# A change to a kernel

A Trainium2 kernel in Tile. Each change is traced through the code before it is run; then its result is given, and at the end why.

## The inputs

From the reference program:

~~~python
D_MODEL = 1024
BATCH = 1
SEQ = 1024
DEPTH = 1
CHUNK = 64
N_PAST_CHUNKS = 8
BAND = (N_PAST_CHUNKS + 1) * CHUNK
ATT_HEADS = 8
ATT_HEAD_DIM = 64
ATT_WIDTH = ATT_HEADS * ATT_HEAD_DIM
MAX_REL = 256
N_REL = 2 * MAX_REL + 1
DN_HEADS = 4
DN_HEAD_DIM = 128
DN_WIDTH = DN_HEADS * DN_HEAD_DIM
CONV_K = 4
D_FF = 4 * D_MODEL
EPS = 1e-6
SPLITS = [ATT_WIDTH, 2 * ATT_WIDTH, 3 * ATT_WIDTH,
          3 * ATT_WIDTH + 3 * DN_WIDTH,
          3 * ATT_WIDTH + 4 * DN_WIDTH,
          3 * ATT_WIDTH + 4 * DN_WIDTH + DN_HEADS]
IN_COLS = 3 * ATT_WIDTH + 4 * DN_WIDTH + 2 * DN_HEADS
kernel_name = "hymba_chunkattn_gdn_hybrid"
_drawn_inputs = setup_inputs
def setup_inputs(seed: int = 0) -> dict:
    key = jax.random.key(seed)
    ks = jax.random.split(key, 16)
    f32 = jnp.float32
    def nrm(k, shape, s):
        return jax.random.normal(k, shape, f32) * s
    x = nrm(ks[0], (BATCH, SEQ, D_MODEL), 1.0)
    mix_norm_gain = 1.0 + nrm(ks[1], (DEPTH, D_MODEL), 0.05)
    w_in = nrm(ks[2], (DEPTH, D_MODEL, IN_COLS), D_MODEL ** -0.5)
    att_q_gain = 1.0 + nrm(ks[3], (DEPTH, ATT_HEAD_DIM), 0.05)
    att_k_gain = 1.0 + nrm(ks[4], (DEPTH, ATT_HEAD_DIM), 0.05)
    rel_bias = nrm(ks[5], (DEPTH, ATT_HEADS, N_REL), 0.2)
    att_out_gain = 1.0 + nrm(ks[6], (DEPTH, ATT_WIDTH), 0.05)
    dn_conv_w = nrm(ks[7], (DEPTH, CONV_K, 3 * DN_WIDTH), CONV_K ** -0.5)
    dn_a_log = jnp.log(jax.random.uniform(ks[8], (DEPTH, DN_HEADS), f32, 1.0, 16.0))
    dt = jnp.exp(jax.random.uniform(ks[9], (DEPTH, DN_HEADS), f32,
                                    float(np.log(1e-3)), float(np.log(1e-1))))
    dn_dt_bias = dt + jnp.log(-jnp.expm1(-dt))
    dn_out_gain = 1.0 + nrm(ks[10], (DEPTH, DN_HEAD_DIM), 0.05)
    w_out = nrm(ks[11], (DEPTH, D_MODEL, D_MODEL), D_MODEL ** -0.5)
    ffn_norm_gain = 1.0 + nrm(ks[12], (DEPTH, D_MODEL), 0.05)
    w_ff1 = nrm(ks[13], (DEPTH, D_MODEL, D_FF), D_MODEL ** -0.5)
    w_ff2 = nrm(ks[14], (DEPTH, D_FF, D_MODEL), D_FF ** -0.5)
    return {"x": x, "mix_norm_gain": mix_norm_gain, "w_in": w_in,
            "att_q_gain": att_q_gain, "att_k_gain": att_k_gain, "rel_bias": rel_bias,
            "att_out_gain": att_out_gain, "dn_conv_w": dn_conv_w, "dn_a_log": dn_a_log,
            "dn_dt_bias": dn_dt_bias, "dn_out_gain": dn_out_gain, "w_out": w_out,
            "ffn_norm_gain": ffn_norm_gain, "w_ff1": w_ff1, "w_ff2": w_ff2}
def setup_inputs(seed=0):
    import zlib
    import numpy as np
    out = dict(_drawn_inputs(seed))
    spreads = {}
    factors = {'dn_out_gain': 2.783, 'att_k_gain': 2.688}
    for name, (base, spread) in spreads.items():
        noise = np.random.default_rng([zlib.crc32(name.encode()), seed]).standard_normal(out[name].shape)
        drawn = base * np.exp(spread * noise) if base else spread * noise
        out[name] = __import__('jax').numpy.asarray(drawn.astype(out[name].dtype))
    for name, factor in factors.items():
        out[name] = (out[name] * factor).astype(out[name].dtype)
    return out
~~~

## The kernel

This version passes the check below. Parts that the changes do not touch are left out, as marked.

~~~python
from contextlib import ExitStack
import concourse.bass as bass
import concourse.tile as tile
from concourse import bass_utils, mybir
from concourse.masks import make_identity
from concourse._compat import with_exitstack
F32 = mybir.dt.float32
F32R = mybir.dt.float32r
AF = mybir.ActivationFunctionType
ALU = mybir.AluOpType
AX = mybir.AxisListType
P = 128
SEQ = 1024
DM = 1024
NKT = DM // P
NT = SEQ // P
TH = 512
TPH = TH // P
ATT_H = 8
ATT_D = 64
MAX_REL = 256
DN_H = 4
CONV_K = 4
DFF = 4 * DM
FB = 512
EPS = 1e-6
NEG = -1.0e30
AQ, AK, AV = 0, 512, 1024
# ... lines 29 to 35 stand in the diff
    ctx: ExitStack,
    tc: tile.TileContext,
    x: bass.AP,
    mix_gain: bass.AP,
    w_in: bass.AP,
    q_gain: bass.AP,
    k_gain: bass.AP,
    bias_win: bass.AP,
    att_gain: bass.AP,
    conv_w: bass.AP,
# ... lines 46 to 53 left out
):
    nc = tc.nc
    PS = bass.MemoryType.PSUM
    cpool = ctx.enter_context(tc.tile_pool(name="cpool", bufs=1))
    wpool = ctx.enter_context(tc.tile_pool(name="wpool", bufs=N_W))
    pages = ctx.enter_context(tc.tile_pool(name="pages", bufs=N_PAGES))
    spool = ctx.enter_context(tc.tile_pool(name="spool", bufs=24))
    dram = ctx.enter_context(tc.tile_pool(name="dram", bufs=1, space=bass.MemoryType.DRAM))
    ps_a = ctx.enter_context(tc.tile_pool(name="ps_a", bufs=3, space=PS))
    ps_t = ctx.enter_context(tc.tile_pool(name="ps_t", bufs=2, space=PS))
    ps_o = ctx.enter_context(tc.tile_pool(name="ps_o", bufs=1, space=PS))
# ... lines 65 to 70 stand in the diff
        return pool.tile([P, 512], F32, tag="bk", name=name)
    def b4(ap):
        return ap.rearrange("p (a b) -> p a b", a=4)
    ident = cpool.tile([P, P], F32, name="ident")
    make_identity(nc, ident)
    tri_u = cpool.tile([P, P], F32, name="tri_u")
    tri_l = cpool.tile([P, P], F32, name="tri_l")
    tri_s = cpool.tile([P, P], F32, name="tri_s")
    ones = cpool.tile([P, P], F32, name="ones")
    nc.gpsimd.memset(ones, 1.0)
    for t, pat, cm, base in ((tri_u, 1, -1, 0), (tri_l, -1, 1, 0), (tri_s, -1, 1, -1)):
# ... lines 82 to 85 left out
    tri_ur = cpool.tile([P, P], F32R, name="tri_ur")
    tri_sr = cpool.tile([P, P], F32R, name="tri_sr")
    nc.vector.tensor_copy(tri_ur, tri_u)
    nc.vector.tensor_copy(tri_sr, tri_s)
    mhalf = cpool.tile([P, 16], F32, name="mhalf")
    nc.gpsimd.memset(mhalf, -0.5)
    def rsqrt(ss, n, scale, eps, name):
        v = small(name + "_v", n)
        nc.gpsimd.tensor_scalar(v, ss, scale, eps, ALU.mult, ALU.add)
# ... lines 95 to 97 left out
        nc.gpsimd.tensor_tensor(t, y, y, ALU.mult)
        nc.gpsimd.tensor_tensor(t, t, v, ALU.mult)
        nc.gpsimd.tensor_scalar(t, t, -0.5, 1.5, ALU.mult, ALU.add)
        r = small(name + "_r", n)
        nc.gpsimd.tensor_tensor(r, y, t, ALU.mult)
        return r
    def split(src, hi, lo, hi_eng, lo_eng):
        if hi_eng is nc.scalar:
            nc.scalar.copy(hi, src)
        else:
            hi_eng.tensor_copy(hi, src)
        lo_eng.tensor_tensor(lo, src, hi.bitcast(F32), ALU.subtract)
    lo_turn = [0]
    def load_w(src, name):
        raw = wpool.tile([P, 512], F32, tag="wr", name=name + "_r", bufs=3)
        nc.sync.dma_start(out=raw, in_=src)
        hi = wpool.tile([P, 512], F32R, tag="wh", name=name + "_h")
        lo = wpool.tile([P, 512], F32R, tag="wl", name=name + "_l")
        lo_turn[0] += 1
        split(raw, hi, lo, nc.scalar, nc.gpsimd if lo_turn[0] % 2 else nc.vector)
        return hi, lo
    def mm3(ps, terms):
        n = 3 * len(terms)
        i = 0
        for (ah, al), (bh, bl) in terms:
            for a, b in ((ah, bh), (ah, bl), (al, bh)):
                nc.tensor.matmul(ps, a, b, start=(i == 0), stop=(i == n - 1))
                i += 1
    def norm_t(xp, gain, dst, col, name):
        ss = small(name + "_ss", 2)
        for j in range(2):
            sq = page(f"{name}_sq{j}")
            nc.scalar.activation(sq, xp[j], AF.Square, accum_out=ss[:, j:j + 1])
        st = small(name + "_st", 1)
        nc.gpsimd.tensor_tensor(st, ss[:, 0:1], ss[:, 1:2], ALU.add)
        r = rsqrt(st, 1, 1.0 / DM, EPS, name)
        for j in range(2):
            xs = page(f"{name}_xs{j}")
            nc.vector.scalar_tensor_tensor(xs, xp[j], r, gain[j], ALU.mult, ALU.mult)
            tp = bank(ps_t, f"{name}_tp{j}")
            for i in range(4):
                nc.tensor.transpose(tp[:, i * P:(i + 1) * P], xs[:, i * P:(i + 1) * P], ident)
            for i in range(4):
                hi, lo = dst[4 * j + i]
# ... lines 142 to 151 stand in the diff
        return t
    mgain = row_gain(mix_gain, "mgain")
    gq = row_load(q_gain, ATT_D, "gq")
    gk = row_load(k_gain, ATT_D, "gk")
    gqk = cpool.tile([P, ATT_D], F32, name="gqk")
    nc.vector.scalar_tensor_tensor(gqk, gq, ATT_D ** -0.5, gk, ALU.mult, ALU.mult)
    again = row_load(att_gain, 512, "again")
    dtb = row_load(dt_bias, DN_H, "dtb")
    nea = row_load(a_log, DN_H, "nea")
    nc.scalar.activation(nea, nea, AF.Exp)
    nc.vector.tensor_scalar(nea, nea, -1.0, None, ALU.mult)
    cw = cpool.tile([P, 12, CONV_K], F32, name="cw")
    nc.sync.dma_start(out=cw, in_=conv_w)
    nc.vector.tensor_scalar(cw, cw, 0.5, None, ALU.mult)
    dng = cpool.tile([P, 1], F32, name="dng")
    nc.sync.dma_start(out=dng, in_=dn_gain)
    tails = cpool.tile([P, 12, 3], F32, name="tails")
    nc.gpsimd.memset(tails, 0.0)
    wab = cpool.tile([P, NKT, 8], F32, name="wab")
# ... lines 171 to 199 stand in the diff
    def proj_T(u, w, ct, name):
        ps = bank(ps_a, name)
        s = slice(ct * P, (ct + 1) * P)
        mm3(ps, [((w[k][0][:, s], w[k][1][:, s]), u[k]) for k in range(NKT)])
        return ps
    def proj_N(u, w, t, name):
        ps = bank(ps_a, name)
# ... lines 207 to 223 stand in the diff
            if hf == 0:
                nc.gpsimd.tensor_copy(tails[:, i, :], raw[:, 512:515])
            y = page(n + "_y")
            nc.vector.tensor_scalar(y, raw[:, 0:512], cw[:, i, 0:1], None, ALU.mult)
# ... lines 228 to 248 stand in the diff
        for t in range(TPH):
            s = slice(t * P, (t + 1) * P)
            for k in range(NKT):
                for i in range(2):
                    nc.tensor.matmul(ps[:, t * 16:(t + 1) * 16], u[k][i][:, s], wab2[:, k, :],
                                     start=(k == 0 and i == 0), stop=(k == NKT - 1 and i == 1))
        pv = ps[:, 0:64].rearrange("p (t c) -> p t c", c=16)
        lo = small(f"ablo{hf}", 16).rearrange("p (t c) -> p t c", c=4)
        hi = small(f"abhi{hf}", 16).rearrange("p (t c) -> p t c", c=4)
        a = small(f"a{hf}", 16)
# ... lines 259 to 261 left out
        nc.scalar.copy(lo, pv[:, :, 8:12])
        nc.vector.tensor_tensor(a3, pv[:, :, 0:4], lo, ALU.add)
        nc.scalar.copy(hi, pv[:, :, 12:16])
        nc.vector.tensor_tensor(b3, pv[:, :, 4:8], hi, ALU.add)
        nc.vector.tensor_tensor(a3, a3, dtb.unsqueeze(1).broadcast_to([P, 4, 4]), ALU.add)
        m = small(f"am{hf}", 16)
        nc.scalar.activation(m, a, AF.Abs)
        nc.scalar.activation(m, m, AF.Exp, scale=-1.0)
        nc.scalar.activation(m, m, AF.Ln, bias=1.0)
        g = small(f"gd{hf}", 16)
        nc.vector.scalar_tensor_tensor(g, a, 0.0, m, ALU.max, ALU.add)
        g3 = g.rearrange("p (t c) -> p t c", c=4)
        nc.vector.tensor_tensor(g3, g3, nea.unsqueeze(1).broadcast_to([P, 4, 4]), ALU.mult)
        beta = cpool.tile([P, 16], F32, name=f"beta{hf}")
        e = small(f"be{hf}", 16)
        nc.scalar.activation(e, b, AF.Exp, scale=-1.0)
        nc.vector.tensor_scalar(e, e, 1.0, None, ALU.add)
        nc.vector.reciprocal(beta, e)
        dps = bank(ps_o, f"dec{hf}")
        for i, m_ in enumerate((tri_u, tri_s, ones)):
            nc.tensor.matmul(dps[:, i * 16:(i + 1) * 16], m_, g, start=True, stop=True)
        edec = cpool.tile([P, 3, 16], F32, name=f"edec{hf}")
        nc.scalar.activation(edec.rearrange("p a b -> p (a b)"), dps[:, 0:48], AF.Exp)
        nbe = cpool.tile([P, 16], F32, name=f"nbe{hf}")
        nc.vector.scalar_tensor_tensor(nbe, beta, -1.0, edec[:, 0, :], ALU.mult, ALU.mult)
        gh = cpool.tile([P, 16], F32R, name=f"gh{hf}")
        gl = cpool.tile([P, 16], F32, name=f"gl{hf}")
# ... lines 289 to 297 stand in the diff
                ps = proj_N(u, w, t, n + "_ps")
                if kind == "v":
                    vs = page(n + "_s")
                    nc.scalar.copy(vs, ps)
                    nc.sync.dma_start(out=v_dr[tt], in_=vs)
                    continue
                sq = page(n + "_sq")
                nc.scalar.activation(sq, ps, AF.Square)
                ss = small(n + "_ss", 8)
                nc.vector.tensor_reduce(ss, sq.rearrange("p (h d) -> p h d", d=ATT_D), AX.X, ALU.add)
                r = rsqrt(ss, 8, 1.0 / ATT_D, EPS, n)
                qn = page(n + "_n")
                q3 = qn.rearrange("p (h d) -> p h d", d=ATT_D)
                nc.vector.tensor_tensor(
                    q3, ps.rearrange("p (h d) -> p h d", d=ATT_D),
                    r.unsqueeze(2).broadcast_to([P, 8, ATT_D]), ALU.mult)
                if kind == "q":
                    nc.gpsimd.tensor_tensor(
                        q3, q3, gqk.unsqueeze(1).broadcast_to([P, 8, ATT_D]), ALU.mult)
                tp = bank(ps_t, n + "_tp")
                for i in range(4):
# ... lines 319 to 345 stand in the diff
                kps = tp
            nr = cpool.tile([P, 8], F32, name=n + "_nr")
            nc.gpsimd.tensor_copy(nr, rsqrt(ssk, 8, 1.0, EPS, n))
# ... lines 349 to 405 stand in the diff
            nc.vector.tensor_tensor(
# ... lines 407 to 421 stand in the diff
                nc.sync.dma_start(
# ... lines 423 to 441 stand in the diff
            nc.tensor.transpose(tp[0:64, h * 64:h * 64 + 64], Y4[0:64, h, 0:64], ident[0:64, 0:64])
        x1 = page(n + "_x1")
# ... lines 444 to 477 stand in the diff
                nc.vector.scalar_tensor_tensor(
# ... lines 479 to 508 stand in the diff
            nc.vector.tensor_reduce(ss, b4(sq), AX.X, ALU.add)
            qs = small(n + "_qs", 4)
            nc.gpsimd.tensor_scalar(qs, pr["nr"][:, 4:8], P ** -0.5, None, ALU.mult)
            q2 = small(n + "_q2", 4)
            nc.gpsimd.tensor_tensor(q2, qs, qs, ALU.mult)
# ... lines 514 to 554 stand in the diff
            w = nk * P
            sums = small(n + "_sum", 16)
            po = bank(ps_o, n + "_o")
            m1 = small(n + "_m1", 8).rearrange("p (e i) -> p e i", e=2)
            nm = small(n + "_nm", 8).rearrange("p (e i) -> p e i", e=2)
            sd = [bank(ps_a, f"{n}_sd{e}") for e in range(2)]
            for pp in range(4):
                ps_ = slice(pp * P, (pp + 1) * P)
                for e in range(2):
                    es = slice(64 * e, 64 * e + 64)
                    nc.tensor.matmul(sd[e][:, ps_], qT[es, ps_], kT[t][es, ps_], start=True, stop=True)
            s2 = [page(f"{n}_s2{e}") for e in range(2)]
            for e in range(2):
                nc.vector.tensor_tensor(s2[e], sd[e], bias2[e], ALU.add)
                nc.vector.tensor_reduce(nm[:, e, :], b4(s2[e]), AX.X, ALU.max, negate=True)
            s1 = {}
            for pp in range(4):
                ps_ = slice(pp * P, (pp + 1) * P)
                if nk:
                    bk = [bank(ps_a, f"{n}_s1{pp}{e}") for e in range(2)]
                    for j in range(nk):
                        for e in range(2):
                            es = slice(64 * e, 64 * e + 64)
                            nc.tensor.matmul(bk[e][:, j * P:(j + 1) * P], qT[es, ps_],
                                             kT[k0 + j][es, ps_], start=True, stop=True)
                    for e in range(2):
                        h = 2 * pp + e
                        sp = page(f"{n}_sp{h}")
                        nc.vector.tensor_tensor_reduce(
                            sp[:, 0:w], bk[e][:, 0:w], bias1[h][:, 512 - w:512],
                            1.0, -3.0e38, ALU.add, ALU.max, m1[:, e, pp:pp + 1])
                        s1[h] = sp
                    nc.vector.scalar_tensor_tensor(nm[:, :, pp], m1[:, :, pp], -1.0, nm[:, :, pp],
                                                   ALU.mult, ALU.min)
                for e in range(2):
                    h = 2 * pp + e
                    nc.scalar.activation(s2[e][:, ps_], s2[e][:, ps_], AF.Exp, bias=nm[:, e, pp:pp + 1],
                                         accum_out=sums[:, 8 + h:9 + h])
                    if nk:
                        nc.scalar.activation(s1[h][:, 0:w], s1[h][:, 0:w], AF.Exp,
                                             bias=nm[:, e, pp:pp + 1], accum_out=sums[:, h:h + 1])
            pd = []
            for e in range(2):
                tp = bank(ps_t, f"{n}_tpd{e}")
                for i in range(4):
                    hs = slice(i * P, (i + 1) * P)
                    nc.tensor.transpose(tp[:, hs], s2[e][:, hs], ident)
                d = page(f"{n}_pd{e}")
                nc.scalar.copy(d, tp)
                pd.append(d)
            for h in range(ATT_H):
                hd = slice(64 * h, 64 * h + 64)
                if nk:
                    tp = bank(ps_t, f"{n}_tps{h}")
                    for j in range(nk):
                        js = slice(j * P, (j + 1) * P)
                        nc.tensor.transpose(tp[:, js], s1[h][:, js], ident)
                    pt = page(f"{n}_pt{h}")
                    nc.vector.tensor_copy(pt[:, 0:w], tp[:, 0:w])
                    for j in range(nk):
                        nc.tensor.matmul(po[:, hd], pt[:, j * P:(j + 1) * P], vt[k0 + j][:, hd],
                                         start=(j == 0), stop=False)
                nc.tensor.matmul(po[:, hd], pd[h % 2][:, (h // 2) * P:(h // 2 + 1) * P], vt[t][:, hd],
                                 start=(nk == 0), stop=True)
            tot = small(n + "_tot", 8)
            if nk:
                nc.vector.tensor_tensor(tot, sums[:, 0:8], sums[:, 8:16], ALU.add)
# ... lines 622 to 624 left out
            o = page(n + "_on")
            nc.vector.tensor_tensor(o.rearrange("p (h d) -> p h d", d=ATT_D),
                                    po.rearrange("p (h d) -> p h d", d=ATT_D),
                                    tot.unsqueeze(2).broadcast_to([P, 8, ATT_D]), ALU.mult)
            sq = page(n + "_osq")
            ss = small(n + "_oss", 1)
            nc.scalar.activation(sq, o, AF.Square, accum_out=ss)
            r = rsqrt(ss, 1, 1.0 / 512, EPS, n)
            on = page(n + "_onn")
            nc.vector.scalar_tensor_tensor(on, o, r, again, ALU.mult, ALU.mult)
# ... lines 635 to 666 stand in the diff
        nb = DFF // FB
        for b in range(nb):
            w1 = [load_w(w_ff1[k * P:(k + 1) * P, b * FB:(b + 1) * FB], f"w1_{b}_{k}")
                  for k in range(NKT)]
            f = [[None] * 4 for _ in range(2)]
            for hf in range(2):
                for ft in range(4):
                    n = f"f{b}{hf}{ft}"
# ... lines 675 to 681 stand in the diff
                    lo = page(n + "_l", F32R)
                    split(r, hi, lo, nc.scalar, nc.vector)
                    f[hf][ft] = (hi, lo)
            for j in range(2):
                w2 = [load_w(w_ff2[b * FB + k * P:b * FB + (k + 1) * P, j * 512:(j + 1) * 512],
                             f"w2_{b}_{j}_{k}") for k in range(4)]
                for t in range(NT):
                    ps = bank(ps_a, f"fo{b}{j}{t}")
                    s = slice((t % 4) * P, (t % 4 + 1) * P)
                    terms = []
                    for k in range(4):
                        hi, lo = f[t // 4][k]
                        terms.append(((hi[:, s], lo[:, s]), w2[k]))
                    mm3(ps, terms)
                    nc.vector.tensor_tensor(hres[t][j], hres[t][j], ps, ALU.add)
                    if b == nb - 1:
                        nc.sync.dma_start(out=out[0, t * P:(t + 1) * P, j * 512:(j + 1) * 512],
                                          in_=hres[t][j])
    def delta_half(hf, u):
        dk = delta_proj(hf, u, DK, 4, "dk")
        dq = delta_proj(hf, u, DQ, 0, "dq")
        ab = ab_proj(hf, u)
        dv = delta_proj(hf, u, DV, 8, "dv")
        gate = gate_proj(hf, u)
        return dk, dq, dv, gate, ab
    def delta_rest(hf, dk, dq, dv, gate, ab):
# ... lines 708 to 722 stand in the diff
        "dn_conv_w", "dn_a_log", "dn_dt_bias", "dn_out_gain", "w_out", "ffn_norm_gain",
        "w_ff1", "w_ff2"]
_OUTS = [((1, 1024, 1024), "float32")]
def _layout(name, a):
    import numpy as np
    if name in ("w_in", "w_out", "w_ff1", "w_ff2"):
        return a[0]
    if name == "rel_bias":
        pos = np.minimum(512 + np.arange(P)[:, None] - np.arange(WIN)[None, :], MAX_REL) + MAX_REL
        return a[0][:, pos]
# ... lines 733 to 737 left out
def kernel(**inputs):
# ... lines 739 to 745 left out
    for name in _INS:
        a = _np.ascontiguousarray(_layout(name, _np.asarray(inputs[name])))
        arrays[f"in_{name}_dram"] = a
        args.append(nc.dram_tensor(f"in_{name}_dram", a.shape, _mybir.dt.from_np(a.dtype), kind="ExternalInput").ap())
    for i, (shape, dtype) in enumerate(_OUTS):
        dt = _mybir.dt.from_np(_np.dtype(dtype))
        args.append(nc.dram_tensor(f"out_{i}_dram", shape, dt, kind="ExternalOutput").ap())
# ... lines 753 to 757 left out
~~~

## The check

Each version is built for the chip and then run in the instruction-level simulator with its race detector on. The run must end, and the outputs must be finite and agree with the reference within bounds. A version can fail by a data race, a semaphore race, a deadlock, NaN or inf, wrong values, a read of memory that it has not written, or a refusal by the build. The simulator fills memory that was never written with NaN and refuses most reads of bytes that still belong to an earlier tile. Tile gives a tile its slot at its first write; tiles of one tag take their slots in the order in which the code first writes them, while other ready work may be reordered; a deadlock over slots is found when the kernel is built.

## Change 1, to the kernel above

~~~diff
--- before.py
+++ after.py
@@ -29,7 +29,7 @@
 DQ, DK, DV = 1536, 2048, 2560
 DG, DAB = 3072, 3584
 WIN = 640
-N_PAGES = 67
+N_PAGES = 46
 N_W = 10
 @with_exitstack
 def hymba_kernel(
@@ -65,6 +65,8 @@
     ps_d = ctx.enter_context(tc.tile_pool(name="ps_d", bufs=2, space=PS))
     def page(name, dt=F32, shape=(P, 512)):
         return pages.tile(list(shape), dt, tag="pg", name=name)
+    def upage(name, dt=F32):
+        return pages.tile([P, 512], dt, tag="u", name=name, bufs=16)
     def small(name, n=16):
         return spool.tile([P, 16], F32, tag="sm", name=name)[:, 0:n]
     def bank(pool, name):
@@ -142,10 +144,14 @@
                 s = slice(i * P, (i + 1) * P)
                 split(tp[:, s], hi[:, col:col + P], lo[:, col:col + P], nc.scalar, nc.vector)
     def row_gain(src, name):
-        g = [page(f"{name}{j}") for j in range(2)]
-        for j in range(2):
-            nc.sync.dma_start(out=g[j], in_=src[:, j * 512:(j + 1) * 512].partition_broadcast(P))
-        return g
+        g = cpool.tile([P, DM], F32, tag="rgain", name=name)
+        nc.sync.dma_start(out=g, in_=src.partition_broadcast(P))
+        return [g[:, 0:512], g[:, 512:1024]]
+    def load_x(t, name):
+        xt = pages.tile([P, DM], F32, tag="x", name=name, bufs=3)
+        with tc.high_priority():
+            nc.sync.dma_start(out=xt, in_=x[0, t * P:(t + 1) * P, :])
+        return [xt[:, 0:512], xt[:, 512:1024]]
     def row_load(src, w, name):
         t = cpool.tile([P, w], F32, name=name)
         nc.sync.dma_start(out=t, in_=src.partition_broadcast(P))
@@ -171,29 +177,19 @@
     nc.sync.dma_start(out=wab, in_=w_in[:, DAB:DAB + 8].rearrange("(k p) c -> p k c", p=P))
     wab2 = cpool.tile([P, NKT, 16], F32R, name="wab2")
     split(wab, wab2[:, :, 0:8], wab2[:, :, 8:16], nc.scalar, nc.vector)
-    xbd = [page(f"xbd{i}").rearrange("p (a b) -> p a b", a=4) for i in range(2)]
-    ybd = [page(f"ybd{i}").rearrange("p (a b) -> p a b", a=4) for i in range(2)]
-    c1 = [page(f"c1{i}").rearrange("p (a b) -> p a b", a=4) for i in range(2)]
-    for t in xbd + ybd + c1:
-        nc.gpsimd.memset(t, 0.0)
     state = [page(f"state{i}").rearrange("p (a b) -> p a b", a=4) for i in range(2)]
     nc.gpsimd.memset(state[0], 0.0)
     q_dr = dram.tile([NT, P, 512], F32, name="q_dr")
     v_dr = dram.tile([NT, P, 512], F32, name="v_dr")
-    a_dr = dram.tile([2, 64, 1024], F32, name="a_dr")
+    k_dr = dram.tile([NT, P, 512], F32, name="k_dr")
+    a_dr = dram.tile([2, 4, P, 512], F32, name="a_dr")
     x_dr = dram.tile([2, 64, 1024], F32, name="x_dr")
     y_dr = dram.tile([2, 64, 1024], F32, name="y_dr")
-    kT = [None] * NT
     mix = [[None, None] for _ in range(NT)]
-    bT = [None] * NT
     def make_u(hf):
-        u = [(page(f"uh{hf}_{k}", F32R), page(f"ul{hf}_{k}", F32R)) for k in range(NKT)]
+        u = [(upage(f"uh{hf}_{k}", F32R), upage(f"ul{hf}_{k}", F32R)) for k in range(NKT)]
         for t in range(TPH):
-            r0 = hf * TH + t * P
-            xp = [page(f"x{hf}{t}{j}") for j in range(2)]
-            for j in range(2):
-                nc.sync.dma_start(out=xp[j], in_=x[0, r0:r0 + P, j * 512:(j + 1) * 512])
-            norm_t(xp, mgain, u, t * P, f"u{hf}{t}")
+            norm_t(load_x(hf * TPH + t, f"x{hf}{t}"), mgain, u, t * P, f"u{hf}{t}")
         return u
     def load_block(col, name):
         return [load_w(w_in[k * P:(k + 1) * P, col:col + 512], f"{name}_{k}") for k in range(NKT)]
@@ -207,17 +203,20 @@
         s = slice(t * P, (t + 1) * P)
         mm3(ps, [((u[k][0][:, s], u[k][1][:, s]), w[k]) for k in range(NKT)])
         return ps
-    def silu2(y, dst, name):
+    def silu2(y, dst, ct, name):
         th = page(name + "_th")
         nc.scalar.activation(th, y, AF.Tanh)
-        nc.vector.scalar_tensor_tensor(dst, th, 1.0, y, ALU.add, ALU.mult)
+        for c in range(4):
+            s = slice(c * P, (c + 1) * P)
+            nc.vector.scalar_tensor_tensor(dst[c][:, ct * P:(ct + 1) * P], th[:, s], 1.0, y[:, s],
+                                           ALU.add, ALU.mult)
     def delta_proj(hf, u, col, base, name):
         w = load_block(col, f"w{name}{hf}")
-        res = []
+        res = [page(f"{name}{hf}c{c}") for c in range(4)]
         for ct in range(4):
             n = f"{name}{hf}{ct}"
             ps = proj_T(u, w, ct, n + "_ps")
-            raw = pages.tile([P, 515], F32, tag="raw", name=n + "_raw", bufs=3)
+            raw = pages.tile([P, 515], F32, tag="raw", name=n + "_raw", bufs=2)
             i = base + ct
             nc.gpsimd.tensor_copy(raw[:, 0:3], tails[:, i, :])
             nc.scalar.copy(raw[:, 3:515], ps)
@@ -228,21 +227,17 @@
             for j in range(1, CONV_K):
                 nc.vector.scalar_tensor_tensor(
                     y, raw[:, j:j + 512], cw[:, i, j:j + 1], y, ALU.mult, ALU.add)
-            d = page(n)
-            silu2(y, d, n)
-            res.append(d)
+            silu2(y, res, ct, n)
         return res
     def gate_proj(hf, u):
         w = load_block(DG, f"wg{hf}")
-        res = []
+        res = [page(f"g{hf}c{c}") for c in range(4)]
         for ct in range(4):
             n = f"g{hf}{ct}"
             ps = proj_T(u, w, ct, n + "_ps")
             y = page(n + "_y")
             nc.scalar.mul(y, ps, 0.5)
-            d = page(n)
-            silu2(y, d, n)
-            res.append(d)
+            silu2(y, res, ct, n)
         return res
     def ab_proj(hf, u):
         ps = bank(ps_o, f"ab{hf}")
@@ -289,9 +284,11 @@
         nc.vector.tensor_copy(gh, g)
         nc.vector.tensor_tensor(gl, g, gh.bitcast(F32), ALU.subtract)
         return dict(beta=beta, edec=edec, nbe=nbe, gh=gh.bitcast(F32), gl=gl)
-    def att_proj(hf, u, order):
+    def att_proj(hf, u, order, keep):
         for col, kind in order:
-            w = load_block(col, f"wa{kind}{hf}")
+            w = keep.pop(kind, None) or load_block(col, f"wa{kind}{hf}")
+            if hf == 0 and kind == order[-1][1]:
+                keep[kind] = w
             for t in range(TPH):
                 tt = hf * TPH + t
                 n = f"a{kind}{tt}"
@@ -319,27 +316,41 @@
                     nc.tensor.transpose(tp[:, i * P:(i + 1) * P], qn[:, i * P:(i + 1) * P], ident)
                 tT = page(n + "_T")
                 nc.scalar.copy(tT, tp)
-                if kind == "q":
-                    nc.sync.dma_start(out=q_dr[tt], in_=tT)
-                else:
-                    kT[tt] = tT
+                nc.sync.dma_start(out=(q_dr if kind == "q" else k_dr)[tt], in_=tT)
     def bc_mask(m):
         return m.unsqueeze(1).broadcast_to([P, 4, P])
     def bc_row(s):
         return s.unsqueeze(2).broadcast_to([P, 4, P])
+    def four(ps, lhs, rhs):
+        for h in range(4):
+            hs = slice(h * P, (h + 1) * P)
+            nc.tensor.matmul(ps[:, hs], lhs(h, hs), rhs(h, hs), start=True, stop=True)
+    def four_t(ps, src):
+        for h in range(4):
+            hs = slice(h * P, (h + 1) * P)
+            nc.tensor.transpose(ps[:, hs], src[:, hs], ident)
+    def decay(n, ab, h4, msk, lhs, eng):
+        g1 = page(n + "g1", F32R)
+        g2 = page(n + "g2", F32R)
+        eng.tensor_tensor(b4(g1), bc_mask(msk), bc_row(ab["gh"][:, h4]), ALU.mult)
+        nc.gpsimd.tensor_tensor(b4(g2), bc_mask(msk), bc_row(ab["gl"][:, h4]), ALU.mult)
+        dp = bank(ps_d, n + "d")
+        nc.tensor.matmul(dp, lhs, g1, start=True, stop=False)
+        nc.tensor.matmul(dp, lhs, g2, start=False, stop=True)
+        L = page(n)
+        nc.scalar.activation(L, dp, AF.Exp)
+        return L
     def delta_prep(hf, dq, dk, ab):
         res = []
         for c in range(4):
             n = f"d{hf}{c}"
-            s = slice(c * P, (c + 1) * P)
             h4 = slice(4 * c, 4 * c + 4)
-            r = {}
+            L = decay(n + "_L", ab, h4, tri_s, tri_ur, nc.vector)
             ssk = small(n + "_ss", 8)
             kps = None
             for i, src in ((1, dq), (0, dk)):
                 tp = bank(ps_t, f"{n}_tp{i}")
-                for h in range(4):
-                    nc.tensor.transpose(tp[:, h * P:(h + 1) * P], src[h][:, s], ident)
+                four_t(tp, src[c])
                 sq = page(f"{n}_sq{i}")
                 nc.scalar.activation(sq, tp, AF.Square)
                 nc.vector.tensor_reduce(ssk[:, 4 * i:4 * i + 4], b4(sq), AX.X, ALU.add)
@@ -349,57 +360,34 @@
             kn = page(n + "_kn")
             nc.vector.tensor_tensor(b4(kn), b4(kps), bc_row(nr[:, 0:4]), ALU.mult)
             tp = bank(ps_t, n + "_tpk")
-            for h in range(4):
-                nc.tensor.transpose(tp[:, h * P:(h + 1) * P], kn[:, h * P:(h + 1) * P], ident)
+            four_t(tp, kn)
             knT = page(n + "_knT")
             nc.scalar.copy(knT, tp)
             ktail = page(n + "_kt")
             nc.gpsimd.tensor_tensor(b4(ktail), b4(kn), bc_row(ab["edec"][:, 1, h4]), ALU.mult)
-            r.update(nr=nr, knT=knT, ktail=ktail)
-            for lab, msk, lhs in (("L", tri_s, tri_ur), ("Lt", tri_u, tri_sr)):
-                g1 = page(f"{n}_{lab}g1", F32R)
-                g2 = page(f"{n}_{lab}g2", F32R)
-                nc.gpsimd.tensor_tensor(b4(g1), bc_mask(msk), bc_row(ab["gh"][:, h4]), ALU.mult)
-                nc.gpsimd.tensor_tensor(b4(g2), bc_mask(msk), bc_row(ab["gl"][:, h4]), ALU.mult)
-                dp = bank(ps_d, f"{n}_{lab}d")
-                nc.tensor.matmul(dp, lhs, g1, start=True, stop=False)
-                nc.tensor.matmul(dp, lhs, g2, start=False, stop=True)
-                L = page(f"{n}_{lab}")
-                nc.scalar.activation(L, dp, AF.Exp)
-                nc.gpsimd.tensor_tensor(
-                    b4(L), b4(L), bc_mask(tri_l if lab == "L" else tri_u), ALU.mult)
-                mp = bank(ps_d, f"{n}_{lab}m")
-                for h in range(4):
-                    hs = slice(h * P, (h + 1) * P)
-                    nc.tensor.matmul(mp[:, hs], knT[:, hs], knT[:, hs] if lab == "L" else dq[h][:, s],
-                                     start=True, stop=True)
-                if lab == "L":
-                    A = page(n + "_A")
-                    for h in range(4):
-                        hs = slice(h * P, (h + 1) * P)
-                        nc.vector.scalar_tensor_tensor(
-                            A[:, hs], mp[:, hs], ab["beta"][:, 4 * c + h:4 * c + h + 1], L[:, hs],
-                            ALU.mult, ALU.mult)
-                    r["A"] = A
-                    for b in range(4):
-                        bs = slice(32 * b, 32 * b + 32)
-                        nc.sync.dma_start(
-                            out=a_dr[hf, 16 * c + 4 * b:16 * c + 4 * b + 4, :].rearrange(
-                                "h (r e) -> r h e", e=32),
-                            in_=b4(A)[bs, :, bs])
-                else:
-                    att = page(n + "_att")
-                    nc.vector.tensor_tensor(att, mp, L, ALU.mult)
-                    r["att"] = att
-            res.append(r)
+            mp = bank(ps_d, n + "_m")
+            four(mp, lambda h, hs: knT[:, hs], lambda h, hs: knT[:, hs])
+            A = page(n + "_A")
+            for h in range(4):
+                hs = slice(h * P, (h + 1) * P)
+                nc.vector.scalar_tensor_tensor(
+                    A[:, hs], mp[:, hs], ab["beta"][:, 4 * c + h:4 * c + h + 1], L[:, hs],
+                    ALU.mult, ALU.mult)
+            nc.sync.dma_start(out=a_dr[hf, c], in_=A)
+            res.append(dict(nr=nr, knT=knT, ktail=ktail))
         return res
     def delta_solve(hf):
-        ad = cpool.tile([64, 32, 32], F32, name="ad", tag="ad")
-        xd = cpool.tile([64, 32, 32], F32, name="xd", tag="xd")
+        ad = pages.tile([64, 32, 32], F32, tag="x", name=f"ad{hf}", bufs=3)
+        xd = pages.tile([64, 32, 32], F32, tag="x", name=f"xd{hf}", bufs=3)
         td = page(f"td{hf}")
-        nc.sync.dma_start(out=ad.rearrange("p r e -> p (r e)"), in_=a_dr[hf])
-        nc.gpsimd.memset(xd, 0.0)
-        nc.gpsimd.memset(xd.rearrange("p r e -> p (r e)")[:, 0:1024:33], 1.0)
+        for c in range(4):
+            for b in range(4):
+                bs = slice(32 * b, 32 * b + 32)
+                p0 = 16 * c + 4 * b
+                nc.sync.dma_start(out=ad[p0:p0 + 4],
+                                  in_=a_dr[hf, c].rearrange("r (h e) -> h r e", h=4)[:, bs, bs])
+        nc.vector.memset(xd, 0.0)
+        nc.vector.memset(xd.rearrange("p r e -> p (r e)")[:, 0:1024:33], 1.0)
         for i in range(31):
             m, w = 31 - i, i + 1
             t3 = td[0:64, 0:m * w].rearrange("p (m w) -> p m w", w=w)
@@ -407,15 +395,17 @@
                 t3,
                 ad[:, i + 1:32, i:i + 1].broadcast_to([64, m, w]),
                 xd[:, i:i + 1, 0:w].broadcast_to([64, m, w]), ALU.mult)
-            nc.vector.tensor_tensor(xd[:, i + 1:32, 0:w], xd[:, i + 1:32, 0:w], t3,
-                                    ALU.subtract)
+            nc.vector.tensor_tensor(xd[:, i + 1:32, 0:w], xd[:, i + 1:32, 0:w], t3, ALU.subtract)
         nc.sync.dma_start(out=x_dr[hf], in_=xd.rearrange("p r e -> p (r e)"))
-        nc.gpsimd.tensor_copy(ad, xd.rearrange("p r e -> p e r"))
+        nc.vector.tensor_copy(ad, xd.rearrange("p r e -> p e r"))
         nc.sync.dma_start(out=y_dr[hf], in_=ad.rearrange("p r e -> p (r e)"))
-    def delta_merge(hf, c, pr):
+    def delta_merge(hf, c):
         n = f"m{hf}{c}"
-        X, Y, C = xbd[c % 2], ybd[c % 2], c1[c % 2]
-        A = b4(pr["A"])
+        Xp, Yp, Cp, Ap = (page(n + k) for k in ("_xb", "_yb", "_cb", "_ab"))
+        X, Y, C = b4(Xp), b4(Yp), b4(Cp)
+        A64 = Ap[64:128, 0:256].rearrange("p (h e) -> p h e", h=4)
+        for t in (Xp, Yp, Cp):
+            nc.gpsimd.memset(t, 0.0)
         for dst, src in ((X, x_dr), (Y, y_dr)):
             for b in range(4):
                 bs = slice(32 * b, 32 * b + 32)
@@ -423,19 +413,18 @@
                     out=dst[bs, :, bs],
                     in_=src[hf, 16 * c + 4 * b:16 * c + 4 * b + 4, :].rearrange(
                         "h (r e) -> r h e", e=32))
-        nc.gpsimd.tensor_copy(C[32:64, :, 0:32], A[32:64, :, 0:32])
-        nc.gpsimd.tensor_copy(C[96:128, :, 64:96], A[96:128, :, 64:96])
+        asrc = a_dr[hf, c].rearrange("r (h e) -> r h e", h=4)
+        for r0, c0 in ((32, 0), (96, 64)):
+            nc.sync.dma_start(out=C[r0:r0 + 32, :, c0:c0 + 32], in_=asrc[r0:r0 + 32, :, c0:c0 + 32])
+        nc.sync.dma_start(out=A64, in_=asrc[64:128, :, 0:64])
         p1 = bank(ps_d, n + "_p1")
-        for h in range(4):
-            nc.tensor.matmul(p1[:, h * P:(h + 1) * P], C[:, h, :], Y[:, h, :], start=True, stop=True)
+        four(p1, lambda h, hs: C[:, h, :], lambda h, hs: Y[:, h, :])
         s1 = page(n + "_s1")
         nc.scalar.copy(s1, p1)
         p2 = bank(ps_d, n + "_p2")
-        for h in range(4):
-            hs = slice(h * P, (h + 1) * P)
-            nc.tensor.matmul(p2[:, hs], X[:, h, :], s1[:, hs], start=True, stop=True)
+        four(p2, lambda h, hs: X[:, h, :], lambda h, hs: s1[:, hs])
         Yf = page(n + "_Y")
-        nc.vector.tensor_tensor(b4(Yf), Y, b4(p2), ALU.subtract)
+        nc.vector.tensor_tensor(Yf, Yp, p2, ALU.subtract)
         Y4 = b4(Yf)
         tp = bank(ps_t, n + "_tp")
         for h in range(4):
@@ -444,34 +433,36 @@
         nc.scalar.copy(x1[0:64, 0:256], tp[0:64, 0:256])
         p3 = bank(ps_d, n + "_p3")
         for h in range(4):
-            nc.tensor.matmul(p3[0:64, h * 64:h * 64 + 64], A[64:128, h, 0:64], Y4[64:128, h, 64:128],
+            nc.tensor.matmul(p3[0:64, h * 64:h * 64 + 64], A64[:, h, :], Y4[64:128, h, 64:128],
                              start=True, stop=True)
-        s3 = page(n + "_s3")
-        nc.scalar.copy(s3[0:64, 0:256], p3[0:64, 0:256])
+        s3 = x1[0:64, 256:512]
+        nc.scalar.copy(s3, p3[0:64, 0:256])
         p4 = bank(ps_d, n + "_p4")
         for h in range(4):
             hs = slice(h * 64, h * 64 + 64)
-            nc.tensor.matmul(p4[0:64, hs], x1[0:64, hs], s3[0:64, hs], start=True, stop=True)
+            nc.tensor.matmul(p4[0:64, hs], x1[0:64, hs], s3[:, hs], start=True, stop=True)
         nc.scalar.mul(Y4[0:64, :, 64:128], p4[0:64, 0:256].rearrange("p (h e) -> p h e", h=4), -1.0)
         return Yf
     def delta_chain(hf, dq, dv, gate, ab, prep):
         for c in range(4):
             n = f"c{hf}{c}"
             tt = hf * 4 + c
-            s = slice(c * P, (c + 1) * P)
             h4 = slice(4 * c, 4 * c + 4)
             pr = prep[c]
-            Y = delta_merge(hf, c, pr)
+            Y = delta_merge(hf, c)
+            Lt = decay(n + "_Lt", ab, h4, tri_u, tri_sr, nc.gpsimd)
+            mp = bank(ps_d, n + "_mt")
+            four(mp, lambda h, hs: pr["knT"][:, hs], lambda h, hs: dq[c][:, hs])
+            att = page(n + "_att")
+            nc.vector.tensor_tensor(att, mp, Lt, ALU.mult)
+            nc.gpsimd.tensor_tensor(b4(att), b4(att), bc_mask(tri_u), ALU.mult)
             tp = bank(ps_t, n + "_tpv")
-            for h in range(4):
-                nc.tensor.transpose(tp[:, h * P:(h + 1) * P], dv[h][:, s], ident)
+            four_t(tp, dv[c])
             vb = page(n + "_vb")
             nc.vector.tensor_tensor(b4(vb), b4(tp), bc_row(ab["beta"][:, h4]), ALU.mult)
             S, S2 = state[tt % 2], state[(tt + 1) % 2]
             pk = bank(ps_d, n + "_pk")
-            for h in range(4):
-                hs = slice(h * P, (h + 1) * P)
-                nc.tensor.matmul(pk[:, hs], pr["knT"][:, hs], S[:, h, :], start=True, stop=True)
+            four(pk, lambda h, hs: pr["knT"][:, hs], lambda h, hs: S[:, h, :])
             rr = page(n + "_r")
             for h in range(4):
                 hs = slice(h * P, (h + 1) * P)
@@ -479,30 +470,22 @@
                     rr[:, hs], pk[:, hs], ab["nbe"][:, 4 * c + h:4 * c + h + 1], vb[:, hs],
                     ALU.mult, ALU.add)
             pvn = bank(ps_d, n + "_pv")
-            for h in range(4):
-                hs = slice(h * P, (h + 1) * P)
-                nc.tensor.matmul(pvn[:, hs], Y[:, hs], rr[:, hs], start=True, stop=True)
+            four(pvn, lambda h, hs: Y[:, hs], lambda h, hs: rr[:, hs])
             vn = page(n + "_vn")
             nc.scalar.copy(vn, pvn)
             pS = bank(ps_d, n + "_pS")
-            for h in range(4):
-                hs = slice(h * P, (h + 1) * P)
-                nc.tensor.matmul(pS[:, hs], pr["ktail"][:, hs], vn[:, hs], start=True, stop=True)
+            four(pS, lambda h, hs: pr["ktail"][:, hs], lambda h, hs: vn[:, hs])
             for h in range(4):
                 nc.vector.scalar_tensor_tensor(
                     S2[:, h, :], S[:, h, :], ab["edec"][:, 2, 4 * c + h:4 * c + h + 1],
                     pS[:, h * P:(h + 1) * P], ALU.mult, ALU.add)
             pq = bank(ps_d, n + "_pq")
-            for h in range(4):
-                nc.tensor.matmul(pq[:, h * P:(h + 1) * P], dq[h][:, s], S[:, h, :], start=True, stop=True)
-            oq = page(n + "_oq")
-            nc.vector.tensor_tensor(b4(oq), b4(pq), bc_row(ab["edec"][:, 0, h4]), ALU.mult)
+            four(pq, lambda h, hs: dq[c][:, hs], lambda h, hs: S[:, h, :])
+            o = page(n + "_o")
+            nc.vector.tensor_tensor(b4(o), b4(pq), bc_row(ab["edec"][:, 0, h4]), ALU.mult)
             po = bank(ps_d, n + "_po")
-            for h in range(4):
-                hs = slice(h * P, (h + 1) * P)
-                nc.tensor.matmul(po[:, hs], pr["att"][:, hs], vn[:, hs], start=True, stop=True)
-            o = page(n + "_o")
-            nc.vector.tensor_tensor(o, oq, po, ALU.add)
+            four(po, lambda h, hs: att[:, hs], lambda h, hs: vn[:, hs])
+            nc.vector.tensor_tensor(o, o, po, ALU.add)
             sq = page(n + "_sq")
             nc.scalar.activation(sq, o, AF.Square)
             ss = small(n + "_ss", 4)
@@ -514,41 +497,39 @@
             nc.gpsimd.tensor_tensor(ss, ss, q2, ALU.mult)
             f = rsqrt(ss, 4, 1.0 / P, EPS, n)
             nc.gpsimd.tensor_tensor(f, f, qs, ALU.mult)
-            on = page(n + "_on")
-            nc.vector.tensor_tensor(b4(on), b4(o), bc_row(f), ALU.mult)
+            nc.vector.tensor_tensor(b4(o), b4(o), bc_row(f), ALU.mult)
             tp = bank(ps_t, n + "_tpo")
-            for h in range(4):
-                nc.tensor.transpose(tp[:, h * P:(h + 1) * P], on[:, h * P:(h + 1) * P], ident)
+            four_t(tp, o)
             bt = page(n + "_bt")
-            for h in range(4):
-                hs = slice(h * P, (h + 1) * P)
-                nc.vector.scalar_tensor_tensor(bt[:, hs], tp[:, hs], dng, gate[h][:, s],
-                                               ALU.mult, ALU.mult)
-            hi = page(n + "_bh", F32R)
-            lo = page(n + "_bl", F32R)
-            split(bt, hi, lo, nc.scalar, nc.gpsimd)
-            mix[tt][1] = (hi, lo)
-    def attention():
+            nc.vector.scalar_tensor_tensor(bt, tp, dng, gate[c], ALU.mult, ALU.mult)
+            mix[tt][1] = bt
+    def attention(after):
+        def bias_page(name, i):
+            b = wpool.tile([P, 512], F32, tag=("wh", "wl")[i % 2], name=name)
+            nc.gpsimd.tensor_copy(b[:, 0:1], after[:, 0:1])
+            return b
         bias1 = []
         for h in range(ATT_H):
-            b = page(f"bias1_{h}")
+            b = bias_page(f"bias1_{h}", h)
             nc.sync.dma_start(out=b, in_=bias_win[h, :, 0:512])
             nc.gpsimd.memset(b[64:128, 0:64], NEG)
             bias1.append(b)
         bias2 = []
         for g in range(2):
-            b = page(f"bias2_{g}")
+            b = bias_page(f"bias2_{g}", g)
             nc.sync.dma_start(out=b4(b), in_=bias_win[g::2, :, 512:640].rearrange("h p c -> p h c"))
             nc.gpsimd.memset(b4(b)[0:64, :, 64:128], NEG)
             bias2.append(b)
-        vt = []
+        kT, vt = [], []
         for t in range(NT):
-            v = page(f"v{t}")
-            nc.sync.dma_start(out=v, in_=v_dr[t])
-            vt.append(v)
+            for lst, src, nm_ in ((kT, k_dr, "k"), (vt, v_dr, "v")):
+                tl = upage(f"{nm_}t{t}")
+                nc.gpsimd.tensor_copy(tl[:, 0:1], after[:, 0:1])
+                nc.sync.dma_start(out=tl, in_=src[t])
+                lst.append(tl)
         for t in range(NT):
             n = f"t{t}"
-            qT = page(n + "_q")
+            qT = pages.tile([P, 512], F32, tag="q", name=n + "_q", bufs=2)
             nc.sync.dma_start(out=qT, in_=q_dr[t])
             k0 = max(0, t - 4)
             nk = t - k0
@@ -635,32 +616,36 @@
             tp = bank(ps_t, n + "_tpo")
             for i in range(4):
                 nc.tensor.transpose(tp[:, i * P:(i + 1) * P], on[:, i * P:(i + 1) * P], ident)
-            hi = page(n + "_ah", F32R)
-            lo = page(n + "_al", F32R)
-            split(tp, hi, lo, nc.scalar, nc.vector)
-            mix[t][0] = (hi, lo)
+            at = page(n + "_at")
+            nc.scalar.copy(at, tp)
+            mix[t][0] = at
     def out_proj():
-        hres = [[page(f"h{t}{j}") for j in range(2)] for t in range(NT)]
-        for t in range(NT):
-            for j in range(2):
-                nc.sync.dma_start(out=hres[t][j], in_=x[0, t * P:(t + 1) * P, j * 512:(j + 1) * 512])
+        hres = [[None, None] for t in range(NT)]
         for j in range(2):
             w = [load_w(w_out[k * P:(k + 1) * P, j * 512:(j + 1) * 512], f"wo{j}_{k}") for k in range(NKT)]
             for t in range(NT):
-                ps = bank(ps_a, f"op{j}{t}")
+                n = f"op{j}{t}"
+                ps = bank(ps_a, n)
                 terms = []
-                for k in (4, 5, 6, 7, 0, 1, 2, 3):
-                    hi, lo = mix[t][k // 4]
-                    s = slice((k % 4) * P, (k % 4 + 1) * P)
-                    terms.append(((hi[:, s], lo[:, s]), w[k]))
+                for g in (1, 0):
+                    hi = page(f"{n}_h{g}", F32R)
+                    lo = page(f"{n}_l{g}", F32R)
+                    split(mix[t][g], hi, lo, nc.scalar, nc.vector)
+                    for k in range(4):
+                        s = slice(k * P, (k + 1) * P)
+                        terms.append(((hi[:, s], lo[:, s]), w[4 * g + k]))
                 mm3(ps, terms)
-                nc.vector.tensor_tensor(hres[t][j], hres[t][j], ps, ALU.add)
+                xt = pages.tile([P, 512], F32, tag="x", name=n + "_x", bufs=3)
+                nc.sync.dma_start(out=xt, in_=x[0, t * P:(t + 1) * P, j * 512:(j + 1) * 512])
+                hres[t][j] = page(f"h{t}{j}")
+                nc.vector.tensor_tensor(hres[t][j], ps, xt, ALU.add)
         return hres
     def ffn(hres):
         fgain = row_gain(ffn_gain, "fgain")
         u2 = []
         for hf in range(2):
-            u = [(page(f"vh{hf}_{k}", F32R), page(f"vl{hf}_{k}", F32R)) for k in range(NKT)]
+            mk = page if hf else upage
+            u = [(mk(f"vh{hf}_{k}", F32R), mk(f"vl{hf}_{k}", F32R)) for k in range(NKT)]
             for t in range(TPH):
                 norm_t(hres[hf * TPH + t], fgain, u, t * P, f"v{hf}{t}")
             u2.append(u)
@@ -675,7 +660,7 @@
                     ps = bank(ps_a, n + "_ps")
                     s = slice(ft * P, (ft + 1) * P)
                     mm3(ps, [((w1[k][0][:, s], w1[k][1][:, s]), u2[hf][k]) for k in range(NKT)])
-                    r = page(n + "_r")
+                    r = pages.tile([P, 512], F32, tag="raw", name=n + "_r", bufs=2)
                     nc.scalar.activation(r, ps, AF.Relu)
                     nc.gpsimd.tensor_tensor(r, r, r, ALU.mult)
                     hi = page(n + "_h", F32R)
@@ -708,15 +693,16 @@
         prep = delta_prep(hf, dq, dk, ab)
         delta_solve(hf)
         delta_chain(hf, dq, dv, gate, ab, prep)
+    keep = {}
     u = make_u(0)
     d0 = delta_half(0, u)
     delta_rest(0, *d0)
-    att_proj(0, u, ((AK, "k"), (AQ, "q"), (AV, "v")))
+    att_proj(0, u, ((AK, "k"), (AQ, "q"), (AV, "v")), keep)
     u = make_u(1)
-    att_proj(1, u, ((AV, "v"), (AK, "k"), (AQ, "q")))
+    att_proj(1, u, ((AV, "v"), (AK, "k"), (AQ, "q")), keep)
     d1 = delta_half(1, u)
     delta_rest(1, *d1)
-    attention()
+    attention(d1[3][3])
     hres = out_proj()
     ffn(hres)
 _INS = ["x", "mix_norm_gain", "w_in", "att_q_gain", "att_k_gain", "rel_bias", "att_out_gain",
~~~

### Trace

1. The hunks in order.
 - `N_PAGES` goes from 67 to 46, so tag "pg" has 46 slots. A new `upage` has tag "u" with 16 slots.
 - `row_gain` moves to cpool tag "rgain". `load_x` uses tag "x" with 3 slots of 4 KiB.
 - The block-diagonal constants and persistent kT go, `k_dr` is new, and `a_dr` becomes [2,4,P,512].
 - `silu2` writes per-chunk pages. Tag "raw" drops to 2 slots. `att_proj` keeps one weight block.
 - `decay`, `four` and `four_t` are factored out; Lt and att move into the chain; solve and merge read A from DRAM.
 - `attention(after)` places biases in "wh"/"wl" and K, V in "u"; qT gets tag "q".
 - `out_proj` splits mix late, loads x through tag "x" and makes `hres` pages. In `ffn`, u2[0] uses "u", u2[1] uses "pg", and r uses "raw".

2. Does the total space grow? The old changed parts are 67·2048 = 137216, raw 3·2080 = 6240 (each slot padded to 32 bytes), and ad and xd 8192, in all 151648 bytes per partition. The new ones are 46·2048 = 94208, u 32768, x 12288, raw 4160, q 4096 and rgain 4096, in all 151616. The new layout is 32 bytes smaller, so a kernel that fitted still fits.

3. Does "rgain" with one slot block? cpool has `bufs=1`. `mgain` is last read in `make_u(1)` and `fgain` is first written in `ffn`, later in the code. The slot frees in time. The operand `src.partition_broadcast(P)` has the form that `row_load` already uses.

4. Can the kept weights starve "wh"? In `att_proj(0,…)` the last kind is "v", so 8 of 10 slots stay held. Only `make_u(1)` stands between, and it loads no weights. `att_proj(1,…)` begins with "v" and does `keep.pop("v")` before any `load_block`, so the hold ends there.

5. Tag "u": `make_u(0)` takes 16, `make_u(1)` 16, kT and vt 16, then vh0/vl0 16. Each group's last reader precedes the next group's first write in the code, and the live count is exactly 16. Tag "x" sees x0 to x3, ad0, xd0, x4 to x7, ad1, xd1, then the `out_proj` tiles. At most three are live, and two in the solve.

6. Is A, now unmasked, still right? `L` lost its `tri_l` product, so A has junk above the diagonal, finite since the decay exponent there is a sum over no terms. The solve reads `ad[:, i+1:32, i:i+1]`, which is strictly below the diagonal: i=0 reads rows 1 to 31, i=15 rows 16 to 31, i=30 row 31. The merge reads rows 32:64 by columns 0:32, rows 96:128 by 64:96, and rows 64:128 by 0:64. All lie below, so no masked element is consumed. `att` does keep its mask by `bc_mask(tri_u)`.

7. Do the layouts match? `ad[p0:p0 + 4]` is [4,32,32], and `a_dr[hf, c].rearrange("r (h e) -> h r e", h=4)[:, bs, bs]` is also [4,32,32]. Its rows p0+h match the write-back index 16c+4b+h in the merge. Partitions move only through dim 0 on the SBUF side. A64 starts at partition 64, as does `Y4[64:128, h, 64:128]`; `s3` and `x1` both start at 0. The p3 and p4 operands agree.

8. Who writes the moved bytes first? `k_dr[tt]` is written in `att_proj` for all tt before `attention`. X, Y and C are memset on gpsimd before the partial DMAs. Each `res[c]` column block is written by its own ct, so all four are covered. `after` is gate page 3, written in `gate_proj(1)`. Nothing is read unwritten.

9. Now the live count of "pg", tag by tag order. In delta_half(0): state 1, dk, dq, dv, gate 16, and two temporaries. In the second half's chain: states 2, earlier mix 4, dq, dv, gate 12, prep 8, giving 26; the merge adds Xp, Yp, Cp, Ap, s1, Yf and x1, giving 33. The rest of the chain drops merge pages before adding its own. Attention at a late t: mix 8 plus up to 7, s1 8, s2 2, pd 2, and a few temporaries, about 30. `out_proj` at j=1, t=0: mix 16, hres 8, split pages 4, then one hres, 29. These close under 46.

10. The same count in `ffn`. `hres` holds 16 "pg" pages from `page(f"h{t}{j}")`, live until the final `nc.vector.tensor_tensor(hres[t][j], hres[t][j], ps, ALU.add)`. u2[1] holds 8·2 = 16 pages through `mk = page if hf else upage`, read again in every block b up to 7. For b=0, f fills hi and lo for two halves of four: 16 pages. The sum is 16+16+16 = 48 against 46 slots. The old count supports the accounting: 16 + 32 + gains 2 + f 16 + r 1 = 67, the old constant exactly.

11. Trip by trip at b=0: f[0][0..3] brings 32 to 40, f[1][0] 42, f[1][1] 44, f[1][2] 46. f[1][3]'s `hi`, the 47th, has no slot. Can something free one? u2[1] is still needed for b=1, and hres for the adds.

12. Could reordering free f[0], whose readers are t=0..3 for both j? The j=0 products with t=0..3 depend on f[0] and w2 only, so they may run early. But f[0] is also read at j=1. The ps_a tiles are first written in code order: fo004 to fo007 come before fo010, and each needs f[1][3] at its k=3 term before it can finish. With three ps_a slots, fo004, fo005 and fo006 at best take a bank and then stay held; fo007 has none, and fo010 stands behind it. So f[0] keeps its last reader pending, and f[1][3] waits on a page that only those readers release. The cycle is closed under every order.

13. Ranking: spaces, layouts and first writers close above. The "pg" shortage of two slots does not depend on timing, and a slot deadlock is found when the kernel is built, ahead of any simulated value. The forecast is a deadlock at the first feed-forward block, on f[1][3].

Verdict before the run: it deadlocks (chance of passing: 4 in 100).

### Result

The version deadlocked.

~~~text
DeadlockException: Deadlock detected!
Tile f013_h_8494 (needed by I-8496, InstTensorCopy from kernel.py::108) is waiting for a slot of tag 'pg' of pool 'pages' (bufs=46); all of that tag's slots are held by f000_h_8270, f000_l_8271, f001_h_8302, f001_l_8303, f002_h_8334, f002_l_8335, f003_h_8366, f003_l_8367, f010_h_8398, f010_l_8399, f011_h_8430, f011_l_8431, f012_h_8462, f012_l_8463, h00_7179, h01_7523, h10_7216, h11_7560, h20_7253, h21_7597, h30_7290, h31_7634, h40_7327, h41_7671, h50_7364, h51_7708, h60_7401, h61_7745, h70_7438, h71_7782, vh1_0_7990, vh1_1_7992, vh1_2_7994, vh1_3_7996, vh1_4_7998, vh1_5_8000, vh1_6_8002, vh1_7 [cut]
Tile w1_1_2_h_8784 (needed by I-8786, InstTensorCopy from kernel.py::108) is waiting for a slot of tag 'wh' of pool 'wpool' (bufs=10); all of that tag's slots are held by w1_1_0_h_8772, w1_1_1_h_8778, w2_0_0_0_h_8500, w2_0_0_1_h_8506, w2_0_0_2_h_8512, w2_0_0_3_h_8518, w2_0_1_0_h_8636, w2_0_1_1_h_8642, w2_0_1_2_h_8648, w2_0_1_3_h_8654.
Tile w1_1_5_r_8800 (needed by I-8801, InstDMACopy from kernel.py::115) is waiting for a slot of tag 'wr' of pool 'wpool' (bufs=3); all of that tag's slots are held by w1_1_2_r_8782, w1_1_3_r_8788, w1_1_4_r_8794.
Tile fo007_8620 (needed by I-8621, InstMatmult from kernel.py::126) is waiting for a slot of tag 'bk' of pool 'ps_a' (bufs=3); all of that tag's slots are held by fo004_8578, fo005_8592, fo006_8606.
If the tiles on a line above must be live at the same time, raise bufs= for their tag or give some of them another tag.
  line 739, in kernel: with _tile.TileContext(nc) as tc:
~~~

## Trying a fix

Steps 10 and 11 found this: the message's `f013_h` is the forty-seventh "pg" page, behind 14 f pages, 16 `hres` pages and 16 `vh1`/`vl1` pages (cut off in the list). Two slots must be supplied; tag "q" has two idle 2 KiB ones after attention.

~~~diff
--- before.py
+++ after.py
@@ -664,6 +664,10 @@
                     nc.scalar.activation(r, ps, AF.Relu)
                     nc.gpsimd.tensor_tensor(r, r, r, ALU.mult)
-                    hi = page(n + "_h", F32R)
-                    lo = page(n + "_l", F32R)
+                    if hf == 1 and ft == 3:
+                        hi = pages.tile([P, 512], F32R, tag="q", name=n + "_h", bufs=2)
+                        lo = pages.tile([P, 512], F32R, tag="q", name=n + "_l", bufs=2)
+                    else:
+                        hi = page(n + "_h", F32R)
+                        lo = page(n + "_l", F32R)
                     split(r, hi, lo, nc.scalar, nc.vector)
                     f[hf][ft] = (hi, lo)
~~~

"pg" now holds 16 + 16 + 14 = 46 pages and "q" the last two, with no added space. The `qT` readers end before the first block. Later blocks wait only for `fo` products of the block before, which need no newer f page. The fit is exact, without lookahead, but each wait ends. A fault in the values or a race that the build error hid remains the main risk. Chance of passing: 87 in 100.

The patched version passed the check.

The pass confirms that the first block builds once f[1][3] has its two pages in tag "q", and that no race or wrong value lay behind the build error; the patched version was not run on a chip. It cures the fault. It leaves no slack: "pg" fills to exactly 46, so the next block's f pages wait for the block before. Tag "x", idle after `out_proj`, could take some of them instead.

## Why change 1 failed

The rule: the pages of one tag that must be live together may not outnumber its slots, since a tile that finds all of them held waits until the last use, read or write, of one of the holders is done. It comes from the message, which lists the tag's holders.

Before change 1 the same `page` calls stood under `N_PAGES = 67`, against a need of 16 + 32 + 16 + 1 = 65. The change moved u2[0] and r to other tags, 17 pages fewer, but took away 21 slots.

On a chip. The build stops while the instructions are being ordered, so no program exists and nothing reaches a chip.

The trace in hindsight. The forecast was right: steps 10 to 12 decided the case.

Step 10 is false in "16 + 32 + gains 2 + f 16 + r 1 = 67, the old constant exactly". The gain pages are last read in `norm_t`, before f[1][3] can be computed, so the old simultaneous need is 65, under 67. The new count of 48 does not rest on it. The step also ends the life of an `hres` page at its final add, but the output DMA reads the page after that; the count stays the same.

Step 9 is false in "The rest of the chain drops merge pages before adding its own": `Yf` is read by the products into `pvn`, after the pages of `att`, `vb` and `rr` have been taken. That adds one page to a phase well below 46 and does not touch the verdict.

The space total of step 2 drew no refusal, and the patched version, with the same total, passed.

To carry over. When a change lowers `bufs` of a shared tag and moves some tiles to other tags, recount the tiles still on it at every phase, the last included, with every reader that a later loop pass keeps pending. Check too whether PSUM slots, taken in code order, block the readers that would free them.
